# A change to a kernel

A Trainium2 kernel in Tile. Each change is traced through the code before it is run; then its result is given, and at the end why.

## The inputs

From the reference program:

~~~python
D_MODEL = 2048
BATCH = 1
SEQ = 256
DEPTH = 1
MIX_WIDTH = D_MODEL
ATTN_WIDTH = MIX_WIDTH // 2
CONV_WIDTH = MIX_WIDTH - ATTN_WIDTH
DIFF_HEAD_DIM = 64
DIFF_V_DIM = 2 * DIFF_HEAD_DIM
N_DIFF_HEADS = ATTN_WIDTH // DIFF_V_DIM
IN_COLS = 3 * ATTN_WIDTH + 2 * CONV_WIDTH
CONV_KERNEL = 31
D_FF = 5632
ROPE_THETA = 10000.0
Q_BLOCK = 128
RMS_EPS = 1e-6
LN_EPS = 1e-5
FFN_RESIDUAL_WEIGHT = 0.5
N_MOD = 9
POS_OFFSET_MAX = 1024
kernel_name = 'hybrid_diffattn_conformer_macaron_block'
_drawn_inputs = setup_inputs
def setup_inputs(seed: int = 0) -> dict:
    key = jax.random.key(seed)
    ks = jax.random.split(key, 32)
    f32 = jnp.float32
    D, F, L = D_MODEL, D_FF, DEPTH
    def nrm(k, shape, s):
        return jax.random.normal(k, shape, f32) * s
    gate_offset = jnp.repeat(jnp.tile(jnp.array([0.0, 0.0, 1.0], f32), 3), D)
    positions = (jnp.arange(SEQ, dtype=jnp.int32)[None, :]
                 + jax.random.randint(ks[2], (BATCH, 1), 0, POS_OFFSET_MAX, dtype=jnp.int32))
    return {
        'x': nrm(ks[0], (BATCH, SEQ, D), 1.0),
        'c': nrm(ks[1], (BATCH, D), 1.0),
        'positions': positions,
        'w_ada': nrm(ks[3], (L, D, N_MOD * D), 0.1 * D ** -0.5),
        'b_ada': nrm(ks[4], (L, N_MOD * D), 0.02) + gate_offset,
        'ffn1_norm': 1.0 + nrm(ks[5], (L, D), 0.02),
        'ffn1_w_gu': nrm(ks[6], (L, D, 2 * F), D ** -0.5),
        'ffn1_w_down': nrm(ks[7], (L, F, D), F ** -0.5),
        'mix_norm': 1.0 + nrm(ks[8], (L, D), 0.02),
        'w_in': nrm(ks[9], (L, D, IN_COLS), D ** -0.5),
        'q_norm': 1.0 + nrm(ks[10], (L, DIFF_HEAD_DIM), 0.02),
        'k_norm': 1.0 + nrm(ks[11], (L, DIFF_HEAD_DIM), 0.02),
        'lambda_q1': nrm(ks[12], (L, DIFF_HEAD_DIM), 0.1),
        'lambda_k1': nrm(ks[13], (L, DIFF_HEAD_DIM), 0.1),
        'lambda_q2': nrm(ks[14], (L, DIFF_HEAD_DIM), 0.1),
        'lambda_k2': nrm(ks[15], (L, DIFF_HEAD_DIM), 0.1),
        'subln': 1.0 + nrm(ks[16], (L, DIFF_V_DIM), 0.02),
        'conv_w': nrm(ks[17], (L, CONV_KERNEL, CONV_WIDTH), CONV_KERNEL ** -0.5),
        'conv_b': nrm(ks[18], (L, CONV_WIDTH), 0.02),
        'conv_ln_g': 1.0 + nrm(ks[19], (L, CONV_WIDTH), 0.02),
        'conv_ln_b': nrm(ks[20], (L, CONV_WIDTH), 0.02),
        'w_out': nrm(ks[21], (L, MIX_WIDTH, D), MIX_WIDTH ** -0.5),
        'ffn2_norm': 1.0 + nrm(ks[22], (L, D), 0.02),
        'ffn2_w_gu': nrm(ks[23], (L, D, 2 * F), D ** -0.5),
        'ffn2_w_down': nrm(ks[24], (L, F, D), F ** -0.5),
    }
def setup_inputs(seed=0):
    import zlib
    import numpy as np
    out = dict(_drawn_inputs(seed))
    spreads = {}
    factors = {'ffn1_norm': 5.569,
     'mix_norm': 3.45,
     'q_norm': 6.116,
     'k_norm': 6.576,
     'lambda_q2': 200.0,
     'subln': 155.055,
     'conv_b': 14.206,
     'conv_ln_g': 179.092,
     'conv_ln_b': 186.564,
     'ffn2_norm': 29.802,
     'lambda_q1': 3.284}
    for name, (base, spread) in spreads.items():
        noise = np.random.default_rng([zlib.crc32(name.encode()), seed]).standard_normal(out[name].shape)
        drawn = base * np.exp(spread * noise) if base else spread * noise
        out[name] = __import__('jax').numpy.asarray(drawn.astype(out[name].dtype))
    for name, factor in factors.items():
        out[name] = (out[name] * factor).astype(out[name].dtype)
    return out
~~~

## The kernel

This version passes the check below.

~~~python
from collections import deque
from contextlib import ExitStack, nullcontext
import numpy as np
import concourse.bass as bass
import concourse.tile as tile
from concourse import mybir
from concourse._compat import with_exitstack
F32 = mybir.dt.float32
F32R = mybir.dt.float32r
BF16 = mybir.dt.bfloat16
I32 = mybir.dt.int32
AF = mybir.ActivationFunctionType
ALU = mybir.AluOpType
AX = mybir.AxisListType
P = 128
D = 2048
S = 256
NT = 2
KT = 16
F = 5632
NCH = 22
NFT = 44
H = 8
DH = 64
CK = 31
UNITS = 3
ADA_OUT = 0.8
PRE = 3
DVE_COLS = 4
TAPS = 7
RMS_EPS = 1e-6
LN_EPS = 1e-5
LAM_INIT = 0.8 - 0.6 * float(np.exp(-0.3 * 0))
NEG = -1e30
_COLS = {}
def _cols():
    pos = 0
    for name, n in (("bada", 144), ("n1", 16), ("nm", 16), ("n2", 16), ("convw", 8 * CK), ("convb", 8),
                    ("lng", 8), ("lnb", 8), ("subln", 1), ("qn", DH), ("kn", DH), ("lam", 4 * DH),
                    ("inv", 32), ("ident", P), ("mask", P)):
        _COLS[name] = (pos, n)
        pos += n
    return pos
NCOLS = _cols()
@with_exitstack
def block_kernel(ctx: ExitStack, tc: tile.TileContext, x_in, c_in, pos_in, w_ada, small, w_gu1, w_dn1,
                 w_in, w_out, w_gu2, w_dn2, out):
    nc = tc.nc
    const = ctx.enter_context(tc.tile_pool(name="const", bufs=1))
    blkp = ctx.enter_context(tc.tile_pool(name="blkp", bufs=32))
    rawp = ctx.enter_context(tc.tile_pool(name="rawp", bufs=4))
    whp = ctx.enter_context(tc.tile_pool(name="whp", bufs=4))
    wlp = ctx.enter_context(tc.tile_pool(name="wlp", bufs=4))
    tmpp = ctx.enter_context(tc.tile_pool(name="tmpp", bufs=6))
    smp = ctx.enter_context(tc.tile_pool(name="smp", bufs=8))
    dramp = ctx.enter_context(tc.tile_pool(name="dramp", bufs=1, space=bass.MemoryType.DRAM))
    accp = ctx.enter_context(tc.tile_pool(name="accp", bufs=6, space=bass.MemoryType.PSUM))
    tpp = ctx.enter_context(tc.tile_pool(name="tpp", bufs=2, space=bass.MemoryType.PSUM))
    uid = [0]
    def nm(s):
        uid[0] += 1
        return f"{s}_{uid[0]}"
    def blk(shape, dtype=F32):
        return blkp.tile(shape, dtype, tag="blk", name=nm("blk"))
    def tmp(shape, dtype=F32):
        return tmpp.tile(shape, dtype, tag="tmp", name=nm("tmp"))
    def sm(shape, tag="sm"):
        return smp.tile(shape, F32, tag=tag, name=nm(tag))
    def acc_tile(shape=(P, 512)):
        return accp.tile(list(shape), F32, tag="acc", name=nm("acc"))
    def tp_tile(shape=(P, 512)):
        return tpp.tile(list(shape), F32, tag="tp", name=nm("tp"))
    c_bc = const.tile([P, D], F32, name="c_bc")
    c_row = [blk([1, 1024]) for _ in range(2)]
    ones_r = tmp([1, P])
    nc.gpsimd.memset(ones_r, 1.0)
    for i in range(2):
        nc.sync.dma_start(out=c_row[i], in_=c_in[:, i * 1024:(i + 1) * 1024])
        for j in range(2):
            pc = acc_tile()
            nc.tensor.matmul(pc, ones_r, c_row[i][:, j * 512:(j + 1) * 512], start=True, stop=True)
            o = (2 * i + j) * 512
            nc.scalar.activation(out=c_bc[:, o:o + 512], in_=pc, func=AF.Silu)
    cst = const.tile([P, NCOLS], F32, name="cst")
    pos_i = const.tile([P, NT], I32, name="pos_i")
    def col(name):
        p0, n = _COLS[name]
        return cst[:, p0:p0 + n]
    ident = col("ident")
    identb = const.tile([P, P], BF16, name="identb")
    maskb = const.tile([P, P], BF16, name="maskb")
    half = const.tile([P, 8], F32, name="half")
    nc.gpsimd.memset(half, -0.5)
    def rstd_of(ss, n, count, eps):
        nc.vector.tensor_scalar(out=ss, in0=ss, scalar1=1.0 / count, scalar2=eps, op0=ALU.mult, op1=ALU.add)
        nc.gpsimd.tensor_tensor(out=ss, in0=ss, in1=half[:, :n], op=ALU.pow)
    bg = deque()
    def fill(n):
        while n > 0 and bg:
            bg.popleft()()
            n -= 1
    def drain():
        while bg:
            bg.popleft()()
    ada_cols = {}
    def ada(j):
        g = j // 8
        if j % 8 == 0:
            ada_cols[g] = const.tile([P, 8], F32, name=f"ada{g}")
        raw = rawp.tile([P, D], F32, tag="raw", name=nm("raw"))
        nc.sync.dma_start(out=raw, in_=w_ada[j])
        nc.vector.tensor_tensor_reduce(out=raw, in0=raw, in1=c_bc, scale=1.0, scalar=0.0, op0=ALU.mult,
                                       op1=ALU.add, accum_out=ada_cols[g][:, j % 8:j % 8 + 1])
        if j % 2 == 1:
            p0, o = _COLS["bada"][0] + j - 1, j % 8 - 1
            nc.vector.tensor_add(out=ada_cols[g][:, o:o + 2], in0=ada_cols[g][:, o:o + 2], in1=cst[:, p0:p0 + 2])
    ada_next = [0]
    credit = [0.0]
    def ada_until(j):
        while ada_next[0] < j:
            ada(ada_next[0])
            ada_next[0] += 1
    def ada_share(r, limit):
        credit[0] += r
        while credit[0] >= 1.0:
            credit[0] -= 1.0
            if ada_next[0] < limit:
                ada(ada_next[0])
                ada_next[0] += 1
    mods = {}
    scales = const.tile([P, 3 * KT], F32, name="scales")
    def modulation(base, k, norm):
        if (base, k) not in mods:
            j = base + 2 * k
            a = ada_cols[j // 8]
            G = scales[:, base // 3 + k:base // 3 + k + 1]
            nc.vector.scalar_tensor_tensor(out=G, in0=a[:, j % 8:j % 8 + 1], scalar=1.0, in1=col(norm)[:, k:k + 1],
                                           op0=ALU.add, op1=ALU.mult)
            mods[base, k] = (G, a[:, j % 8 + 1:j % 8 + 2])
        return mods[base, k]
    def gate(base, scale):
        g = sm([P, KT], "gate")
        for i in range(2):
            nc.vector.tensor_scalar(out=g[:, 8 * i:8 * i + 8], in0=ada_cols[base // 8 + i], scalar1=scale,
                                    scalar2=None, op0=ALU.mult)
        tp = tp_tile()
        nc.tensor.transpose(tp[:KT, :P], g, ident)
        row = tmp([KT, P])
        nc.scalar.copy(out=row, in_=tp[:KT, :P])
        line = dramp.tile([KT, P], F32, name=nm("gate_line"))
        nc.sync.dma_start(out=line, in_=row)
        res = []
        for pr in range(2):
            b = blk([P, 2, 512])
            src = line[8 * pr:8 * pr + 8, :].rearrange("k p -> (k p)").partition_broadcast(P)
            nc.sync.dma_start(out=b.rearrange("p a b -> p (a b)"), in_=src)
            res += [b[:, 0, :], b[:, 1, :]]
        return res
    def w_tile(src, held=False):
        raw = rawp.tile([P, 4, 512], F32, tag="raw", name=nm("raw"))
        nc.sync.dma_start(out=raw, in_=src.rearrange("p (k n) -> p k n", k=4))
        parts = []
        for h in range(2):
            hi = blk([P, 2, 512], F32R) if held else whp.tile([P, 2, 512], F32R, tag="whi", name=nm("whi"))
            nc.scalar.copy(out=hi, in_=raw[:, 2 * h:2 * h + 2, :])
            lo = blk([P, 2, 512], F32R) if held else wlp.tile([P, 2, 512], F32R, tag="wlo", name=nm("wlo"))
            nc.vector.tensor_sub(out=lo, in0=raw[:, 2 * h:2 * h + 2, :], in1=hi.bitcast(F32))
            parts.append((hi, lo))
        return lambda j: (parts[j // 2][0][:, j % 2, :], parts[j // 2][1][:, j % 2, :])
    def mm3(acc, a, w, start, stop):
        ah, al = a
        wh, wl = w
        nc.tensor.matmul(acc, ah, wh, start=start, stop=False)
        nc.tensor.matmul(acc, ah, wl, start=False, stop=False)
        nc.tensor.matmul(acc, al, wh, start=False, stop=stop)
    def mm_tile(accs, w, act, k0, start, stop, ts=(0, 1)):
        for j in range(4):
            for t in ts:
                mm3(accs[t], act(k0 + j, t), w(j), start and j == 0, stop and j == 3)
    def split_from_psum(tp, hi, lo):
        nc.scalar.copy(out=hi, in_=tp)
        nc.vector.tensor_sub(out=lo, in0=tp, in1=hi.bitcast(F32))
    x = []
    def square_sum(n, t, dst, vec=False):
        q = tmp([P, 512])
        if vec:
            nc.vector.tensor_tensor_reduce(out=q, in0=x[n][:, t, :], in1=x[n][:, t, :], scale=1.0, scalar=0.0,
                                           op0=ALU.mult, op1=ALU.add, accum_out=dst[:, t, n:n + 1])
            return
        nc.scalar.activation(out=q, in_=x[n][:, t, :], func=AF.Square, accum_out=dst[:, t, n:n + 1])
    class Norm:
        def __init__(self, base, norm, ss_, dve_cols=2):
            self.base, self.norm, self.ss, self.dve_cols = base, norm, ss_, dve_cols
            self.r = [None] * NT
            self.hh, self.hl = [None] * 4, [None] * 4
            self.done = set()
        def rstd(self, t):
            r = sm([P, 1], "rstd")
            nc.vector.tensor_reduce(out=r, in_=self.ss[:, t, :], axis=AX.X, op=ALU.add)
            rstd_of(r, 1, D, RMS_EPS)
            self.r[t] = r
        def begin(self, kb, t, vec):
            if self.r[t] is None:
                self.rstd(t)
            if self.hh[kb] is None:
                self.hh[kb], self.hl[kb] = blk([P, 4, S], F32R), blk([P, 4, S], F32R)
            xn = tmp([P, 512])
            if vec:
                nc.vector.tensor_scalar(out=xn, in0=x[kb][:, t, :], scalar1=self.r[t], scalar2=None, op0=ALU.mult)
            else:
                nc.scalar.activation(out=xn, in_=x[kb][:, t, :], func=AF.Identity, scale=self.r[t])
            tp = tp_tile((P, 4, P))
            for j in range(4):
                nc.tensor.transpose(tp[:, j, :], xn[:, j * P:(j + 1) * P], ident)
            return tp, tmp([P, 4, P])
        def tile(self, st_, kb, t, j):
            tp, hf = st_
            G, SH = modulation(self.base, 4 * kb + j, self.norm)
            hi = self.hh[kb][:, j, t * P:(t + 1) * P]
            nc.vector.tensor_scalar(out=hf[:, j, :], in0=tp[:, j, :], scalar1=G, scalar2=SH, op0=ALU.mult,
                                    op1=ALU.add)
            nc.scalar.copy(out=hi, in_=hf[:, j, :])
            self.last = nc.vector.tensor_sub(out=self.hl[kb][:, j, t * P:(t + 1) * P], in0=hf[:, j, :],
                                             in1=hi.bitcast(F32))
        def piece(self, kb, t, fine=False):
            if (kb, t) in self.done:
                return
            self.done.add((kb, t))
            st_ = self.begin(kb, t, fine)
            if fine:
                for j in range(4):
                    self.tile(st_, kb, t, j)
                return
            tp, hf = st_
            hi = self.hh[kb][:, :, t * P:(t + 1) * P]
            lo = self.hl[kb][:, :, t * P:(t + 1) * P]
            for j in range(4):
                G, SH = modulation(self.base, 4 * kb + j, self.norm)
                if j < self.dve_cols:
                    nc.vector.tensor_scalar(out=hf[:, j, :], in0=tp[:, j, :], scalar1=G, scalar2=SH, op0=ALU.mult,
                                            op1=ALU.add)
                else:
                    nc.scalar.activation(out=hf[:, j, :], in_=tp[:, j, :], func=AF.Identity, scale=G, bias=SH)
            nc.scalar.copy(out=hi, in_=hf)
            nc.vector.tensor_sub(out=lo, in0=hf, in1=hi.bitcast(F32))
        def act(self, k, t):
            sl_ = (slice(None), k % 4, slice(t * P, (t + 1) * P))
            return self.hh[k // 4][sl_], self.hl[k // 4][sl_]
    HOLD = 3
    HOLD_DN = 2
    def ffn(st, w_gu, w_dn, gate_base, ada_a, ada_b, nxt, n_a2):
        base = st.base
        act = st.act
        parts = [None] * NCH
        last_part = [None]
        def stage_a(c, w, accs, ts):
            mm_tile(accs, w, act, 0, True, True, ts)
            if parts[c] is None:
                parts[c] = blk([P, NT, 512])
            for t in ts:
                last_part[0] = nc.scalar.copy(out=parts[c][:, t, :], in_=accs[t])
        def pieces(after=None):
            for kb in range(1, 4 if after else 3):
                if ada_next[0] >= base + 8 * kb + 8:
                    with tc.issue_after(after.ins) if after else nullcontext():
                        for t in range(NT):
                            st.piece(kb, t)
        if not st.done:
            sts = [st.begin(0, t, True) for t in range(NT)]
            accs, ws = [[acc_tile() for _ in range(NT)] for _ in range(3)], []
            for j in range(4):
                ada_until(base + 2 * j + 2)
                if j < 3:
                    ws.append(w_tile(w_gu[j, 0], True))
                for t in range(NT):
                    st.done.add((0, t))
                    st.tile(sts[t], 0, t, j)
            for j in range(4):
                for c in range(3):
                    for t in range(NT):
                        mm3(accs[c][t], act(j, t), ws[c](j), j == 0, j == 3)
            for c in range(3):
                parts[c] = blk([P, NT, 512])
                for t in range(NT):
                    nc.scalar.copy(out=parts[c][:, t, :], in_=accs[c][t])
        else:
            first = [(c, w_tile(w_gu[c, 0], c > 0), [acc_tile() for _ in range(NT)]) for c in range(3)]
            for t in range(NT):
                for c, w, accs in first:
                    stage_a(c, w, accs, (t,))
            with tc.issue_after(st.last.ins):
                ada_share(ada_a[0] * 3, ada_a[1])
        for c in range(3, NCH):
            w = w_tile(w_gu[c, 0])
            stage_a(c, w, [acc_tile() for _ in range(NT)], (0, 1))
            ada_share(ada_a[0], ada_a[1])
            pieces()
        start_of = [1] * NCH
        for c in range(3, 3 + n_a2):
            ada_until(base + 16)
            pieces(last_part[0])
            w = w_tile(w_gu[c, 1])
            accs = [acc_tile() for _ in range(NT)]
            mm_tile(accs, w, act, 4, True, True)
            for t in range(NT):
                nc.vector.tensor_add(out=parts[c][:, t, :], in0=accs[t], in1=parts[c][:, t, :])
            ada_share(ada_a[0], ada_a[1])
            start_of[c] = 2
        aT = [None] * NCH
        def finish(c, accs):
            p = parts[c]
            tp = tp_tile((P, 2, S))
            for t in range(NT):
                nc.vector.tensor_add(out=p[:, t, :], in0=accs[t], in1=p[:, t, :])
                nc.scalar.activation(out=p[:, t, :256], in_=p[:, t, :256], func=AF.Silu)
                nc.vector.tensor_mul(out=p[:, t, 256:], in0=p[:, t, :256], in1=p[:, t, 256:])
                for i in range(2):
                    nc.tensor.transpose(tp[:, i, t * P:(t + 1) * P], p[:, t, 256 + i * P:256 + (i + 1) * P], ident)
            a = blk([P, 2, 2, S], F32R)
            split_from_psum(tp, a[:, 0], a[:, 1])
            aT[c] = a
        groups = [[0, 1, 2]] + [[c] for c in range(3, NCH)]
        pend = []
        for g in groups:
            accs = {c: [acc_tile() for _ in range(NT)] for c in g}
            for pc in range(start_of[g[0]], 4):
                ada_until(base + 8 * pc + 8)
                pieces(last_part[0])
                for c in g:
                    w = w_tile(w_gu[c, pc])
                    mm_tile(accs[c], w, act, 4 * pc, pc == start_of[c], pc == 3)
                    if len(g) > 1:
                        ada_share(ada_a[0], ada_a[1])
                        pieces(last_part[0])
                    else:
                        ada_share(ada_b[0], ada_b[1])
                    if pc == start_of[c]:
                        while pend:
                            finish(*pend.pop(0))
            for c in g:
                pend.append((c, accs[c]))
        def a_act(k, t):
            a = aT[k // 2]
            return a[:, 0, k % 2, t * P:(t + 1) * P], a[:, 1, k % 2, t * P:(t + 1) * P]
        gbc = None
        def evac(n, accs, ts=(0, 1)):
            for t in ts:
                m = tmp([P, 512])
                nc.vector.tensor_mul(out=m, in0=accs[t], in1=gbc[n])
                nc.vector.tensor_add(out=x[n][:, t, :], in0=x[n][:, t, :], in1=m)
                if nxt is None:
                    nc.sync.dma_start(out=out[t * P:(t + 1) * P, n * 512:(n + 1) * 512], in_=x[n][:, t, :])
                else:
                    square_sum(n, t, nxt.ss)
        prev = None
        for n in range(4):
            accs = [acc_tile() for _ in range(NT)]
            held = []
            for pc in range(11):
                hold = n == 3 and pc >= 11 - HOLD_DN
                w = w_tile(w_dn[n, pc], hold and pc == 10)
                ada_share(ada_b[0], ada_b[1])
                if hold:
                    held.append((pc, w))
                    continue
                mm_tile(accs, w, a_act, 4 * pc, pc == 0, pc == 10)
                if pc == 0:
                    while pend:
                        finish(*pend.pop(0))
                    if prev is not None:
                        evac(*prev)
                        prev = None
                if n == 0 and pc == 6 and nxt is norm_m:
                    attention_constants()
                if n == 0 and pc == 2:
                    ada_until(gate_base + 16)
                    gbc = gate(gate_base, 0.5)
            if held:
                if nxt is not None:
                    ada_until(nxt.base + 32)
                for t in range(NT):
                    for pc, w in held:
                        mm_tile(accs, w, a_act, 4 * pc, pc == 0, pc == 10, (t,))
                    evac(n, accs, (t,))
                    if nxt is not None:
                        nxt.piece(0, t, True)
            prev = (n, accs)
    gcs = {}
    nlam = const.tile([P, 1], F32, name="nlam")
    sl = const.tile([P, 1], F32, name="sl")
    lsum = const.tile([P, 2], F32, name="lsum")
    def attention_constants():
        nc.vector.tensor_copy(out=identb, in_=ident)
        nc.vector.tensor_copy(out=maskb, in_=col("mask"))
        pos_f = const.tile([P, NT], F32, name="pos_f")
        nc.vector.tensor_copy(out=pos_f, in_=pos_i)
        ang = const.tile([P, NT, 32], F32, name="ang")
        for t in range(NT):
            nc.vector.tensor_scalar(out=ang[:, t, :], in0=col("inv"), scalar1=pos_f[:, t:t + 1], scalar2=None,
                                    op0=ALU.mult)
        trig = tmp([P, 2, NT, 32])
        two_pi = 2.0 * np.pi
        pieces, rest = [], two_pi
        for bits in (5, 13, 21):
            v = float(np.floor(rest * 2.0 ** bits) / 2.0 ** bits)
            pieces.append(v)
            rest -= v
        pieces.append(float(np.float32(rest)))
        magic = 1.5 * 2.0 ** 23
        for i, (quarter, shift) in enumerate(((0.25, np.pi / 2), (0.0, 0.0))):
            kq = tmp([P, NT, 32])
            nc.vector.tensor_scalar(out=kq, in0=ang, scalar1=1.0 / two_pi, scalar2=quarter, op0=ALU.mult, op1=ALU.add)
            nc.vector.tensor_scalar(out=kq, in0=kq, scalar1=magic, scalar2=None, op0=ALU.add)
            nc.vector.tensor_scalar(out=kq, in0=kq, scalar1=-magic, scalar2=None, op0=ALU.add)
            r = trig[:, i]
            src = ang
            for v in pieces:
                nc.vector.scalar_tensor_tensor(out=r, in0=kq, scalar=-v, in1=src, op0=ALU.mult, op1=ALU.add)
                src = r
            if shift:
                nc.vector.tensor_scalar(out=r, in0=r, scalar1=shift, scalar2=None, op0=ALU.add)
            nc.vector.tensor_scalar(out=r, in0=r, scalar1=3.1415925, scalar2=-3.1415925, op0=ALU.min, op1=ALU.max)
        nc.scalar.activation(out=trig, in_=trig, func=AF.Sin)
        for name, sc in (("qn", 0.125), ("kn", 1.0)):
            g = col(name)
            gc = const.tile([P, NT, DH], F32, name=f"gc_{name}")
            gs = const.tile([P, NT, DH], F32, name=f"gs_{name}")
            for t in range(NT):
                for h2 in range(2):
                    o = slice(32 * h2, 32 * h2 + 32)
                    r = slice(32 - 32 * h2, 64 - 32 * h2)
                    nc.vector.scalar_tensor_tensor(out=gc[:, t, o], in0=trig[:, 0, t, :], scalar=sc, in1=g[:, o],
                                                   op0=ALU.mult, op1=ALU.mult)
                    nc.vector.scalar_tensor_tensor(out=gs[:, t, o], in0=trig[:, 1, t, :], scalar=sc if h2 else -sc,
                                                   in1=g[:, r], op0=ALU.mult, op1=ALU.mult)
            gcs[name] = (gc, gs)
        lam_p = col("lam")
        for i in range(2):
            lt = tmp([P, DH])
            nc.vector.tensor_tensor_reduce(out=lt, in0=lam_p[:, 2 * i * DH:(2 * i + 1) * DH],
                                           in1=lam_p[:, (2 * i + 1) * DH:(2 * i + 2) * DH], scale=1.0, scalar=0.0,
                                           op0=ALU.mult, op1=ALU.add, accum_out=lsum[:, i:i + 1])
        nc.vector.tensor_scalar(out=sl, in0=col("subln"), scalar1=1.0 - LAM_INIT, scalar2=None, op0=ALU.mult)
    norm1 = Norm(0, "n1", sm([P, NT, 4], "ss"))
    norm_m = Norm(48, "nm", sm([P, NT, 4], "ss"), DVE_COLS)
    norm2 = Norm(96, "n2", sm([P, NT, 4], "ss"))
    for n in range(4):
        b = blk([P, NT, 512])
        nc.sync.dma_start(out=b, in_=x_in[:, n * 512:(n + 1) * 512].rearrange("(t p) n -> p t n", p=P))
        x.append(b)
        for t in range(NT):
            square_sum(n, t, norm1.ss, t == 1)
    nc.sync.dma_start(out=cst, in_=small)
    nc.sync.dma_start(out=pos_i, in_=pos_in)
    ffn(norm1, w_gu1, w_dn1, 32, (0.78, 32), (0.67, 96), norm_m, 5)
    st = norm_m
    act = st.act
    upad = [None] * 4
    ytile = [blk([P, 4, S]) for _ in range(2)]
    def conv_tap(cc, i, j):
        ct = 2 * cc + i
        y = ytile[ct // 4][:, ct % 4, :]
        p0 = _COLS["convw"][0] + ct * CK + j
        w = cst[:, p0:p0 + 1]
        u = upad[cc][:, i, j:j + S]
        if j == 0:
            b0 = _COLS["convb"][0] + ct
            nc.scalar.activation(out=y, in_=u, func=AF.Identity, scale=w, bias=cst[:, b0:b0 + 1])
        else:
            nc.vector.scalar_tensor_tensor(out=y, in0=u, scalar=w, in1=y, op0=ALU.mult, op1=ALU.add)
    def conv_chunk(cc, accs):
        tp = tp_tile((P, 2, S))
        for t in range(NT):
            sg = tmp([P, 256])
            nc.scalar.activation(out=sg, in_=accs[t][:, 256:], func=AF.Sigmoid)
            u = tmp([P, 256])
            nc.vector.tensor_mul(out=u, in0=accs[t][:, :256], in1=sg)
            for i in range(2):
                nc.tensor.transpose(tp[:, i, t * P:(t + 1) * P], u[:, i * P:(i + 1) * P], ident)
        ub = blk([P, 2, S + CK - 1])
        nc.gpsimd.memset(ub[:, :, :CK - 1], 0.0)
        nc.scalar.copy(out=ub[:, :, CK - 1:], in_=tp)
        upad[cc] = ub
        for j in range(CK):
            for i in range(2):
                bg.append(lambda i=i, j=j: conv_tap(cc, i, j))
    qT, kz, vv, rq_of = {}, {}, {}, {}
    def qk_chunk(name, g, accs):
        gc, gs = gcs["qn" if name == "q" else "kn"]
        if name == "q":
            dst = blk([P, 4, S])
            qT[g] = dst
        else:
            dst = [blk([P, 4, S]) for _ in range(2)]
            nc.gpsimd.memset(dst[0][DH:, :, :], 0.0)
            nc.gpsimd.memset(dst[1][:DH, :, :], 0.0)
            kz[g] = dst
        for t in range(NT):
            a3 = accs[t].rearrange("p (h d) -> p h d", d=DH)
            sq = tmp([P, 8, DH])
            rs = sm([P, 8], "rs8")
            for i in range(8):
                nc.scalar.activation(out=sq[:, i, :], in_=a3[:, i, :], func=AF.Square, accum_out=rs[:, i:i + 1])
            rstd_of(rs, 8, DH, RMS_EPS)
            if name == "q":
                rq_of[g, t] = rs
            A = tmp([P, 8, DH])
            nc.vector.tensor_mul(out=A, in0=a3, in1=gc[:, t, :].unsqueeze(1).to_broadcast([P, 8, DH]))
            B = tmp([P, 8, DH])
            for h2 in range(2):
                o = slice(32 * h2, 32 * h2 + 32)
                r = slice(32 - 32 * h2, 64 - 32 * h2)
                nc.vector.tensor_mul(out=B[:, :, o], in0=a3[:, :, r],
                                     in1=gs[:, t, o].unsqueeze(1).to_broadcast([P, 8, 32]))
            nc.vector.tensor_add(out=A, in0=A, in1=B)
            if name == "k":
                for i in range(8):
                    nc.scalar.activation(out=A[:, i, :], in_=A[:, i, :], func=AF.Identity, scale=rs[:, i:i + 1])
            tp = tp_tile((P, 4, P))
            Af = A.rearrange("p h d -> p (h d)")
            for i in range(4):
                nc.tensor.transpose(tp[:, i, :], Af[:, i * P:(i + 1) * P], ident)
            ts = slice(t * P, (t + 1) * P)
            if name == "q":
                nc.scalar.copy(out=dst[:, :, ts], in_=tp)
            else:
                nc.scalar.copy(out=dst[0][:DH, :, ts], in_=tp[:DH])
                nc.scalar.copy(out=dst[1][DH:, :, ts], in_=tp[DH:])
    def v_chunk(g, accs):
        v = blk([P, NT, 512])
        for t in range(NT):
            nc.scalar.copy(out=v[:, t, :], in_=accs[t])
        vv[g] = v
    mh, ml = [None] * 4, [None] * 4
    avs = {}
    aTs_of = {}
    def attn_probs(g, qb, hh_):
        nk = qb + 1
        sc = acc_tile((P, 2, S))
        for m in range(2):
            for kb in range(nk):
                o = sc[:, m, kb * P:(kb + 1) * P]
                nc.tensor.matmul(o, qT[g][:, hh_, qb * P:(qb + 1) * P], kz[g][m][:, hh_, kb * P:(kb + 1) * P],
                                 start=True, stop=kb != qb)
                if kb == qb:
                    nc.tensor.matmul(o, identb, maskb, start=False, stop=True)
        nmax = sm([P, 2], "nmax")
        nc.vector.tensor_reduce(out=nmax, in_=sc[:, :, :nk * P], axis=AX.X, op=ALU.max, negate=True)
        rq = rq_of[g, qb][:, 2 * hh_:2 * hh_ + 2]
        nc.vector.tensor_mul(out=nmax, in0=nmax, in1=rq)
        pr = tmp([P, 2, S])
        sums = sm([P, 2], "sums")
        for m in range(2):
            nc.scalar.activation(out=pr[:, m, :nk * P], in_=sc[:, m, :nk * P], func=AF.Exp, bias=nmax[:, m:m + 1],
                                 scale=rq[:, m:m + 1], accum_out=sums[:, m:m + 1])
        nc.vector.reciprocal(out=sums, in_=sums)
        nc.vector.tensor_mul(out=sums[:, 1:2], in0=sums[:, 1:2], in1=nlam)
        nc.scalar.activation(out=pr[:, 1, :nk * P], in_=pr[:, 1, :nk * P], func=AF.Identity, scale=sums[:, 1:2])
        nc.vector.scalar_tensor_tensor(out=pr[:, 0, :nk * P], in0=pr[:, 0, :nk * P], scalar=sums[:, 0:1],
                                       in1=pr[:, 1, :nk * P], op0=ALU.mult, op1=ALU.add)
        tp = tp_tile((P, 2, P))
        for kb in range(nk):
            nc.tensor.transpose(tp[:, kb, :], pr[:, 0, kb * P:(kb + 1) * P], ident)
        if hh_ == 0:
            aTs_of[g, qb] = blk([P, 4, 2, P])
        nc.scalar.copy(out=aTs_of[g, qb][:, hh_, :nk, :], in_=tp[:, :nk, :])
    def attn_av(g, qb, hh_):
        nk = qb + 1
        aTs = aTs_of[g, qb][:, hh_]
        if hh_ == 0:
            avs[(g, qb)] = acc_tile((P, 4, P))
        av = avs[(g, qb)]
        for kb in range(nk):
            nc.tensor.matmul(av[:, hh_, :], aTs[:, kb, :], vv[g][:, kb, hh_ * P:(hh_ + 1) * P],
                             start=kb == 0, stop=kb == nk - 1)
        if hh_ == 3:
            sq = tmp([P, 4, P])
            rs = sm([P, 4], "rs4")
            for i in range(4):
                nc.scalar.activation(out=sq[:, i, :], in_=av[:, i, :], func=AF.Square, accum_out=rs[:, i:i + 1])
            rstd_of(rs, 4, 2 * DH, RMS_EPS)
            on = tmp([P, 4, P])
            for i in range(4):
                nc.scalar.activation(out=on[:, i, :], in_=av[:, i, :], func=AF.Identity, scale=rs[:, i:i + 1])
            tp2 = tp_tile((P, 4, P))
            for i in range(4):
                nc.tensor.transpose(tp2[:, i, :], on[:, i, :], ident)
            if mh[g] is None:
                mh[g], ml[g] = blk([P, 4, S], F32R), blk([P, 4, S], F32R)
            ts = slice(qb * P, (qb + 1) * P)
            hi = mh[g][:, :, ts]
            nc.scalar.activation(out=hi, in_=tp2, func=AF.Identity, scale=sl)
            nc.vector.scalar_tensor_tensor(out=ml[g][:, :, ts], in0=tp2, scalar=sl, in1=hi.bitcast(F32),
                                           op0=ALU.mult, op1=ALU.subtract)
    def conv_ln():
        ones = tmp([P, 1])
        nc.gpsimd.memset(ones, 1.0 / 1024.0)
        def channel_mean(src):
            m = tp_tile((P, NT))
            for t in range(NT):
                for ct in range(8):
                    nc.tensor.matmul(m[:, t:t + 1], src[ct // 4][:, ct % 4, t * P:(t + 1) * P], ones,
                                     start=ct == 0, stop=ct == 7)
            return m
        def spread(v):
            r = tp_tile((P, S))
            for t in range(NT):
                nc.tensor.transpose(r[:, t * P:(t + 1) * P], v[:, t:t + 1].to_broadcast([P, P]), ident)
            return r
        mv = sm([P, NT], "rv")
        nc.vector.tensor_copy(out=mv, in_=channel_mean(ytile))
        mean = spread(mv)
        sqs = []
        for b in range(2):
            nc.vector.tensor_sub(out=ytile[b], in0=ytile[b], in1=mean.unsqueeze(1).to_broadcast([P, 4, S]))
            q = blk([P, 4, S])
            nc.scalar.activation(out=q, in_=ytile[b], func=AF.Square)
            sqs.append(q)
        rv = sm([P, NT], "rv")
        nc.vector.tensor_scalar(out=rv, in0=channel_mean(sqs), scalar1=LN_EPS, scalar2=None, op0=ALU.add)
        nc.gpsimd.tensor_tensor(out=rv, in0=rv, in1=half[:, :NT], op=ALU.pow)
        rs = spread(rv)
        for b in range(2):
            nc.vector.tensor_mul(out=ytile[b], in0=ytile[b], in1=rs.unsqueeze(1).to_broadcast([P, 4, S]))
            g0, b0 = _COLS["lng"][0] + 4 * b, _COLS["lnb"][0] + 4 * b
            for i in range(4):
                nc.scalar.activation(out=ytile[b][:, i, :], in_=ytile[b][:, i, :], func=AF.Silu,
                                     scale=cst[:, g0 + i:g0 + i + 1], bias=cst[:, b0 + i:b0 + i + 1])
            mh[2 + b], ml[2 + b] = blk([P, 4, S], F32R), blk([P, 4, S], F32R)
            nc.scalar.copy(out=mh[2 + b], in_=ytile[b])
            nc.vector.tensor_sub(out=ml[2 + b], in0=ytile[b], in1=mh[2 + b].bitcast(F32))
    kinds = [("q", 0), ("k", 0), ("q", 1), ("k", 1), ("v", 0), ("v", 1)]
    probs, avq = deque(), deque()
    def finish_mix(ci, accs):
        if ci < 4:
            conv_chunk(ci, accs)
            return
        kind, g = kinds[ci - 4]
        if kind == "v":
            v_chunk(g, accs)
            avq.extend((g, qb, h_) for qb in range(2) for h_ in range(4))
        else:
            qk_chunk(kind, g, accs)
            if kind == "k":
                if g == 0:
                    nc.scalar.activation(out=lsum, in_=lsum, func=AF.Exp)
                    nc.vector.tensor_sub(out=nlam, in0=lsum[:, 1:2], in1=lsum[:, 0:1])
                    nc.vector.tensor_scalar(out=nlam, in0=nlam, scalar1=-LAM_INIT, scalar2=None, op0=ALU.add)
                probs.extend((g, qb, h_) for qb in range(2) for h_ in range(4))
    pend = []
    first = [(c, w_tile(w_in[c, 0], c > 0), [acc_tile() for _ in range(NT)]) for c in range(HOLD)]
    for t in range(NT):
        for c, w, accs in first:
            mm_tile(accs, w, act, 0, True, False, (t,))
    for ci in range(10):
        p0 = 1 if ci < HOLD else 0
        accs = first[ci][2] if ci < HOLD else [acc_tile() for _ in range(NT)]
        for pc in range(p0, 4):
            for t in range(NT):
                st.piece(pc, t)
            w = w_tile(w_in[ci, pc], ci == 0 and pc <= PRE)
            mm_tile(accs, w, act, 4 * pc, pc == 0, pc == 3)
            if pc == p0:
                while pend:
                    finish_mix(*pend.pop(0))
            fill(TAPS)
            for _ in range(UNITS):
                if probs:
                    attn_probs(*probs.popleft())
                if avq:
                    attn_av(*avq.popleft())
        pend.append((ci, accs))
    while pend:
        finish_mix(*pend.pop(0))
    while probs:
        attn_probs(*probs.popleft())
    drain()
    while avq:
        attn_av(*avq.popleft())
    conv_ln()
    gbc = gate(80, 1.0)
    def m_act(k, t):
        return mh[k // 4][:, k % 4, t * P:(t + 1) * P], ml[k // 4][:, k % 4, t * P:(t + 1) * P]
    def evac_out(n, accs, ts=(0, 1)):
        for t in ts:
            m = tmp([P, 512])
            nc.vector.tensor_mul(out=m, in0=accs[t], in1=gbc[n])
            nc.vector.tensor_add(out=x[n][:, t, :], in0=x[n][:, t, :], in1=m)
            square_sum(n, t, norm2.ss)
    accs = {}
    def out_tile(n, pc, start, stop, held=False):
        w = w_tile(w_out[n, pc], held)
        if start:
            accs[n] = [acc_tile() for _ in range(NT)]
        if held:
            return w
        mm_tile(accs[n], w, m_act, 4 * pc, start, stop)
        ada_share(ADA_OUT, 112)
    for pc in range(4):
        for n in range(3):
            out_tile(n, pc, pc == 0, pc == 3)
    held = []
    out_tile(3, 0, True, False)
    for pc in range(1, 4):
        held.append((pc, out_tile(3, pc, False, False, True)))
    for n in range(3):
        evac_out(n, accs[n])
    ada_until(104)
    for t in range(NT):
        for pc, w in held:
            mm_tile(accs[3], w, m_act, 4 * pc, False, pc == 3, (t,))
        evac_out(3, accs[3], (t,))
        norm2.piece(0, t, True)
    ffn(norm2, w_gu2, w_dn2, 128, (0.78, 128), (0.5, 144), None, 3)
def _f(a):
    return np.ascontiguousarray(a)
def _layout(inputs):
    g = {k: np.asarray(v) for k, v in inputs.items()}
    def cols(v, n):
        return v.reshape(n, P).T
    order = []
    for sh, sc, gt in ((0, 1, 2), (3, 4, 5), (6, 7, 8)):
        for k in range(KT):
            order += [(sc, k), (sh, k)]
        order += [(gt, k) for k in range(KT)]
    rows = [m * KT + k for m, k in order]
    w_ada = g["w_ada"][0].T.reshape(144, P, D)[rows]
    b_ada = g["b_ada"][0].reshape(144, P)[rows].T
    def rep(v):
        return np.broadcast_to(v.reshape(1, -1), (P, v.size))
    inv = (10000.0 ** (-np.arange(0, DH, 2, dtype=np.float64) / DH)).astype(np.float32)
    mask = np.where(np.arange(P)[None, :] <= np.arange(P)[:, None], 0.0, NEG).astype(np.float32)
    conv_w = g["conv_w"][0].T.reshape(8, P, CK).transpose(1, 0, 2).reshape(P, 8 * CK)
    parts = {
        "bada": b_ada, "n1": cols(g["ffn1_norm"][0], 16), "nm": cols(g["mix_norm"][0], 16),
        "n2": cols(g["ffn2_norm"][0], 16), "convw": conv_w, "convb": cols(g["conv_b"][0], 8),
        "lng": cols(g["conv_ln_g"][0], 8), "lnb": cols(g["conv_ln_b"][0], 8), "subln": cols(g["subln"][0], 1),
        "qn": rep(g["q_norm"][0]), "kn": rep(g["k_norm"][0]),
        "lam": rep(np.concatenate([g["lambda_q1"][0], g["lambda_k1"][0], g["lambda_q2"][0], g["lambda_k2"][0]])),
        "inv": rep(inv), "ident": np.eye(P, dtype=np.float32), "mask": mask,
    }
    small = np.concatenate([parts[n] for n in _COLS], axis=1)
    def tiles(w, cols_list):
        k = w.shape[0]
        w4 = w.reshape(k // 512, 4, P, -1)
        res = np.empty((len(cols_list), k // 512, P, 4, 512), w.dtype)
        for i, cl in enumerate(cols_list):
            o = 0
            for a, b in cl:
                res[i, :, :, :, o:o + b - a] = w4[..., a:b].transpose(0, 2, 1, 3)
                o += b - a
        return res.reshape(len(cols_list), k // 512, P, 2048)
    gu = [[(256 * c, 256 * c + 256), (F + 256 * c, F + 256 * c + 256)] for c in range(NCH)]
    dn = [[(512 * n, 512 * n + 512)] for n in range(4)]
    wi = [[(3072 + 256 * c, 3328 + 256 * c), (4096 + 256 * c, 4352 + 256 * c)] for c in range(4)]
    for m, hg in ((0, 0), (1, 0), (0, 1), (1, 1), (2, 0), (2, 1)):
        wi.append([(1024 * m + 512 * hg, 1024 * m + 512 * hg + 512)])
    return {
        "x": _f(g["x"][0]), "c": _f(g["c"]), "positions": _f(g["positions"][0].reshape(NT, P).T),
        "w_ada": _f(w_ada), "small": _f(small),
        "w_gu1": tiles(g["ffn1_w_gu"][0], gu), "w_dn1": tiles(g["ffn1_w_down"][0], dn),
        "w_in": tiles(g["w_in"][0], wi), "w_out": tiles(g["w_out"][0], dn),
        "w_gu2": tiles(g["ffn2_w_gu"][0], gu), "w_dn2": tiles(g["ffn2_w_down"][0], dn),
    }
def kernel(**inputs):
    import concourse.bacc as bacc
    from concourse.bass_utils import run_bass_kernel_spmd
    nc = bacc.Bacc("TRN2", target_bir_lowering=False, num_devices=1, dynamic_dma_scratch_size=1024)
    arrays, args = {}, []
    for name, a in _layout(inputs).items():
        arrays[f"in_{name}_dram"] = a
        args.append(nc.dram_tensor(f"in_{name}_dram", a.shape, mybir.dt.from_np(a.dtype), kind="ExternalInput").ap())
    o = nc.dram_tensor("out_0_dram", (S, D), F32, kind="ExternalOutput").ap()
    with tile.TileContext(nc) as tc:
        block_kernel(tc, *args, o)
    r = run_bass_kernel_spmd(nc, [arrays], core_ids=[0])
    return r.results[0]["out_0_dram"].reshape(1, S, D)
~~~

## The check

Each version is built for the chip and then run in the instruction-level simulator with its race detector on. The run must end, and the outputs must be finite and agree with the reference within bounds. A version can fail by a data race, a semaphore race, a deadlock, NaN or inf, wrong values, a read of memory that it has not written, or a refusal by the build. The simulator fills memory that was never written with NaN and refuses most reads of bytes that still belong to an earlier tile. Tile gives a tile its slot at its first write; tiles of one tag take their slots in the order in which the code first writes them, while other ready work may be reordered; a deadlock over slots is found when the kernel is built.

## Change 1, to the kernel above

~~~diff
--- before.py
+++ after.py
@@ -27,6 +27,8 @@
 ADA_OUT = 0.8
 PRE = 3
 DVE_COLS = 4
+AHEAD = 3
+EXT = (1,) * 3 + (2,) * 3 + (3,) * 5
 TAPS = 7
 RMS_EPS = 1e-6
 LN_EPS = 1e-5
@@ -35,9 +37,9 @@
 _COLS = {}
 def _cols():
     pos = 0
-    for name, n in (("bada", 144), ("n1", 16), ("nm", 16), ("n2", 16), ("convw", 8 * CK), ("convb", 8),
-                    ("lng", 8), ("lnb", 8), ("subln", 1), ("qn", DH), ("kn", DH), ("lam", 4 * DH),
-                    ("inv", 32), ("ident", P), ("mask", P)):
+    for name, n in (("bada", 144), ("ident", P), ("n1", 16), ("nm", 16), ("n2", 16), ("convw", 8 * CK),
+                    ("convb", 8), ("lng", 8), ("lnb", 8), ("subln", 1), ("qn", DH), ("kn", DH), ("lam", 4 * DH),
+                    ("inv", 32), ("mask", P)):
         _COLS[name] = (pos, n)
         pos += n
     return pos
@@ -156,27 +158,31 @@
             nc.sync.dma_start(out=b.rearrange("p a b -> p (a b)"), in_=src)
             res += [b[:, 0, :], b[:, 1, :]]
         return res
-    def w_tile(src, held=False):
+    w_dma = [None]
+    def w_tile(src, held=False, ks=(0, 4)):
+        k0, n = ks[0], ks[1] - ks[0]
         raw = rawp.tile([P, 4, 512], F32, tag="raw", name=nm("raw"))
-        nc.sync.dma_start(out=raw, in_=src.rearrange("p (k n) -> p k n", k=4))
-        parts = []
-        for h in range(2):
+        w_dma[0] = nc.sync.dma_start(out=raw[:, :n, :], in_=src.rearrange("p (k n) -> p k n", k=4)[:, k0:k0 + n, :])
+        views = {}
+        for h in range(0, n, 2):
+            m = min(2, n - h)
             hi = blk([P, 2, 512], F32R) if held else whp.tile([P, 2, 512], F32R, tag="whi", name=nm("whi"))
-            nc.scalar.copy(out=hi, in_=raw[:, 2 * h:2 * h + 2, :])
+            nc.scalar.copy(out=hi[:, :m, :], in_=raw[:, h:h + m, :])
             lo = blk([P, 2, 512], F32R) if held else wlp.tile([P, 2, 512], F32R, tag="wlo", name=nm("wlo"))
-            nc.vector.tensor_sub(out=lo, in0=raw[:, 2 * h:2 * h + 2, :], in1=hi.bitcast(F32))
-            parts.append((hi, lo))
-        return lambda j: (parts[j // 2][0][:, j % 2, :], parts[j // 2][1][:, j % 2, :])
+            nc.vector.tensor_sub(out=lo[:, :m, :], in0=raw[:, h:h + m, :], in1=hi[:, :m, :].bitcast(F32))
+            for j in range(m):
+                views[k0 + h + j] = (hi[:, j, :], lo[:, j, :])
+        return lambda j: views[j]
     def mm3(acc, a, w, start, stop):
         ah, al = a
         wh, wl = w
         nc.tensor.matmul(acc, ah, wh, start=start, stop=False)
         nc.tensor.matmul(acc, ah, wl, start=False, stop=False)
         nc.tensor.matmul(acc, al, wh, start=False, stop=stop)
-    def mm_tile(accs, w, act, k0, start, stop, ts=(0, 1)):
-        for j in range(4):
+    def mm_tile(accs, w, act, k0, start, stop, ts=(0, 1), ks=(0, 4)):
+        for j in range(*ks):
             for t in ts:
-                mm3(accs[t], act(k0 + j, t), w(j), start and j == 0, stop and j == 3)
+                mm3(accs[t], act(k0 + j, t), w(j), start and j == ks[0], stop and j == ks[1] - 1)
     def split_from_psum(tp, hi, lo):
         nc.scalar.copy(out=hi, in_=tp)
         nc.vector.tensor_sub(out=lo, in0=tp, in1=hi.bitcast(F32))
@@ -248,41 +254,45 @@
             return self.hh[k // 4][sl_], self.hl[k // 4][sl_]
     HOLD = 3
     HOLD_DN = 2
-    def ffn(st, w_gu, w_dn, gate_base, ada_a, ada_b, nxt, n_a2):
+    def ffn(st, w_gu, w_dn, gate_base, ada_a, ada_b, nxt, n_a2, n_a3):
         base = st.base
         act = st.act
         parts = [None] * NCH
         last_part = [None]
-        def stage_a(c, w, accs, ts):
-            mm_tile(accs, w, act, 0, True, True, ts)
+        def stage_a(c, w, accs, ts, n=4):
+            mm_tile(accs, w, act, 0, True, True, ts, (0, n))
             if parts[c] is None:
                 parts[c] = blk([P, NT, 512])
             for t in ts:
                 last_part[0] = nc.scalar.copy(out=parts[c][:, t, :], in_=accs[t])
         def pieces(after=None):
-            for kb in range(1, 4 if after else 3):
+            for kb in range(1, 4 if after and not any(e < 4 for e in ext) else 3):
                 if ada_next[0] >= base + 8 * kb + 8:
                     with tc.issue_after(after.ins) if after else nullcontext():
                         for t in range(NT):
                             st.piece(kb, t)
+        begun = 4 * bool(st.done)
+        ext = [4] * NCH
         if not st.done:
             sts = [st.begin(0, t, True) for t in range(NT)]
-            accs, ws = [[acc_tile() for _ in range(NT)] for _ in range(3)], []
-            for j in range(4):
-                ada_until(base + 2 * j + 2)
-                if j < 3:
-                    ws.append(w_tile(w_gu[j, 0], True))
-                for t in range(NT):
-                    st.done.add((0, t))
-                    st.tile(sts[t], 0, t, j)
-            for j in range(4):
-                for c in range(3):
-                    for t in range(NT):
-                        mm3(accs[c][t], act(j, t), ws[c](j), j == 0, j == 3)
-            for c in range(3):
-                parts[c] = blk([P, NT, 512])
-                for t in range(NT):
-                    nc.scalar.copy(out=parts[c][:, t, :], in_=accs[c][t])
+            ws = []
+            for c in range(NCH + AHEAD):
+                if c < NCH:
+                    ext[c] = EXT[c] if c < len(EXT) else 4
+                    while begun < ext[c]:
+                        with tc.issue_after(w_dma[0].ins) if c else nullcontext():
+                            ada_until(base + 2 * begun + 2)
+                        for t in range(NT):
+                            st.done.add((0, t))
+                            st.tile(sts[t], 0, t, begun)
+                        begun += 1
+                    ws.append(w_tile(w_gu[c, 0], False, (0, ext[c])))
+                    with tc.issue_after(w_dma[0].ins):
+                        ada_share(ada_a[0] * ext[c] / 4, ada_a[1])
+                if c >= AHEAD:
+                    cc = c - AHEAD
+                    stage_a(cc, ws[cc], [acc_tile() for _ in range(NT)], (0, 1), ext[cc])
+                    pieces()
         else:
             first = [(c, w_tile(w_gu[c, 0], c > 0), [acc_tile() for _ in range(NT)]) for c in range(3)]
             for t in range(NT):
@@ -290,22 +300,33 @@
                     stage_a(c, w, accs, (t,))
             with tc.issue_after(st.last.ins):
                 ada_share(ada_a[0] * 3, ada_a[1])
-        for c in range(3, NCH):
-            w = w_tile(w_gu[c, 0])
-            stage_a(c, w, [acc_tile() for _ in range(NT)], (0, 1))
-            ada_share(ada_a[0], ada_a[1])
-            pieces()
-        start_of = [1] * NCH
+            for c in range(3, NCH):
+                w = w_tile(w_gu[c, 0])
+                stage_a(c, w, [acc_tile() for _ in range(NT)], (0, 1))
+                ada_share(ada_a[0], ada_a[1])
+                pieces()
+        def segments(c, first, last):
+            left = [(0, (ext[c], 4))] if first == 0 and ext[c] < 4 else []
+            return left + [(pc, (0, 4)) for pc in range(max(first, 1), last)]
+        start_of = [0] * NCH
         for c in range(3, 3 + n_a2):
-            ada_until(base + 16)
+            upto = 2 if c < 3 + n_a2 - n_a3 else 3
+            ada_until(base + 8 * upto)
+            if nxt is norm_m and c == 3:
+                with tc.issue_after(w_dma[0].ins):
+                    nc.sync.dma_start(out=cst[:, first_cols:], in_=small[:, first_cols:])
+                    nc.sync.dma_start(out=pos_i, in_=pos_in)
             pieces(last_part[0])
-            w = w_tile(w_gu[c, 1])
             accs = [acc_tile() for _ in range(NT)]
-            mm_tile(accs, w, act, 4, True, True)
+            seg = segments(c, 0, upto)
+            for i, (pc, ks) in enumerate(seg):
+                w = w_tile(w_gu[c, pc], False, ks)
+                mm_tile(accs, w, act, 4 * pc, i == 0, i == len(seg) - 1, (0, 1), ks)
+            ext[c] = 4
             for t in range(NT):
                 nc.vector.tensor_add(out=parts[c][:, t, :], in0=accs[t], in1=parts[c][:, t, :])
             ada_share(ada_a[0], ada_a[1])
-            start_of[c] = 2
+            start_of[c] = upto
         aT = [None] * NCH
         def finish(c, accs):
             p = parts[c]
@@ -323,18 +344,19 @@
         pend = []
         for g in groups:
             accs = {c: [acc_tile() for _ in range(NT)] for c in g}
-            for pc in range(start_of[g[0]], 4):
+            for i, (pc, ks) in enumerate(segments(g[0], start_of[g[0]], 4)):
                 ada_until(base + 8 * pc + 8)
                 pieces(last_part[0])
                 for c in g:
-                    w = w_tile(w_gu[c, pc])
-                    mm_tile(accs[c], w, act, 4 * pc, pc == start_of[c], pc == 3)
+                    w = w_tile(w_gu[c, pc], False, ks)
+                    mm_tile(accs[c], w, act, 4 * pc, i == 0, pc == 3, (0, 1), ks)
+                    ext[c] = 4
                     if len(g) > 1:
                         ada_share(ada_a[0], ada_a[1])
                         pieces(last_part[0])
                     else:
                         ada_share(ada_b[0], ada_b[1])
-                    if pc == start_of[c]:
+                    if i == 0:
                         while pend:
                             finish(*pend.pop(0))
             for c in g:
@@ -450,9 +472,9 @@
         x.append(b)
         for t in range(NT):
             square_sum(n, t, norm1.ss, t == 1)
-    nc.sync.dma_start(out=cst, in_=small)
-    nc.sync.dma_start(out=pos_i, in_=pos_in)
-    ffn(norm1, w_gu1, w_dn1, 32, (0.78, 32), (0.67, 96), norm_m, 5)
+    first_cols = _COLS["nm"][0]
+    nc.sync.dma_start(out=cst[:, :first_cols], in_=small[:, :first_cols])
+    ffn(norm1, w_gu1, w_dn1, 32, (0.78, 32), (0.67, 96), norm_m, 8, 2)
     st = norm_m
     act = st.act
     upad = [None] * 4
@@ -711,7 +733,7 @@
             mm_tile(accs[3], w, m_act, 4 * pc, False, pc == 3, (t,))
         evac_out(3, accs[3], (t,))
         norm2.piece(0, t, True)
-    ffn(norm2, w_gu2, w_dn2, 128, (0.78, 128), (0.5, 144), None, 3)
+    ffn(norm2, w_gu2, w_dn2, 128, (0.78, 128), (0.5, 144), None, 3, 0)
 def _f(a):
     return np.ascontiguousarray(a)
 def _layout(inputs):
~~~

### Trace

1. Hunks in order.
- Constants: `AHEAD = 3`; `EXT` has 11 entries, 1,1,1,2,2,2,3,3,3,3,3.
- `_cols`: `ident` moves behind `bada`; column offsets in `cst` change.
- `w_tile`: loads k-rows `ks` only; one "whi" and one "wlo" tile per pair of rows; records `w_dma`.
- `mm_tile`: loops over `ks`; start and stop follow its ends.
- `ffn` head: `stage_a` takes `n`; `pieces` depends on `ext`; new look-ahead loop with unheld weights (pools `rawp`, `whp`, `wlp`, 4 slots each; "acc", 6 slots; "blk", 32).
- The `range(3, NCH)` loop moves into the `else`; `segments`; `start_of` starts at 0; late DMA of `cst[:, first_cols:]` and `pos_i`.
- Group loop runs over `segments`.
- First DMA loads only `cst[:, :first_cols]`; `ffn` calls gain `n_a3` (2 and 0).

2. Layout. `small` is built by `[parts[n] for n in _COLS]`, so host and kernel share the new order. `bada` 0..143, `ident` 144..271, `n1` 272..287, so `first_cols` = 288. Is anything past 288 read before the late DMA at `c == 3`? Up to there the readers are `ada` (`bada`), the transposes in `begin` (`ident`) and `modulation(0, k, "n1")`, all below 288. `nm`, `inv`, `mask` and `pos_i` are first read in `attention_constants` and `nxt.piece`, in the down projection, traced after that DMA. `first_cols` is assigned before `ffn(norm1, ...)` is called, so the closure resolves.

3. `w_tile` with partial rows. For `ks=(0,1)`: `raw[:, :1]` is written, `hi[:, :1]` and `lo[:, :1]` are written, `views` holds key 0. For `(0,3)`: h=0 gives keys 0 and 1, h=2 gives key 2, using two tiles per tag. For `(1,4)`: keys 1, 2, 3. `mm_tile` asks only for `range(*ks)`, so no unwritten row is read.

4. Slot demand in the look-ahead loop. `ws.append(w_tile(w_gu[c, 0], False, (0, ext[c])))` runs three chunks before `stage_a(cc, ...)`. Tiles per tag: chunks 0..5 take one each (whi 0..5), chunks 6 onward take two each (chunk 6: whi 6, 7; chunk 7: 8, 9; chunk 8: 10, 11; chunk 9: 12, 13). Four slots exist. Tile n needs the release of tile n-4, which comes after the matmuls that read it.
- c=3: whi 0..3 are written, four slots, then `stage_a(0)` frees whi 0.
- c=4: whi 4 takes that slot; `stage_a(1)` frees whi 1.
- c=5: whi 5 takes it; `stage_a(2)` frees whi 2.
- c=6: whi 6 takes the slot of whi 2. Whi 7 needs whi 3, which is freed by the matmuls of `stage_a(3)`, traced later in this trip.
So from c=6 on, a write precedes in code the reader that frees its slot. This alone is no cycle: ready work may be reordered, and the matmuls of chunk 3 need whi/wlo 3, `act(0..1)` and two "acc" slots.

5. Does the "acc" tag close a cycle? Chunk cc uses acc 2cc and 2cc+1 (after four `pc` tiles already released). They need chunk cc-3's accumulators released by `nc.scalar.copy(out=parts[c][:, t, :], in_=accs[t])`. That copy is the first write of a "blk" tile, a different tag from "whi". Dependency chain for whi 13 (chunk 9, h=2): needs whi 9 released, so chunk 7's matmuls, so acc of chunk 4 evacuated and whi 8, 9 written. Every link points to a lower chunk. At the last load, c=21, the second tile needs chunk 19's matmuls, which need chunk 16's evacuation. The evacuation copy of chunk 16 is traced at c=19, before the whi copies of c=21, so it need not overtake a blocked whi copy on ScalarE.

6. Does the "blk" order tie the evacuation to later work? Blk first writes in the loop: `hh[0]`, `hl[0]` at c=0, `parts[cc]`, and `hh/hl[1..2]` from `pieces()`. `parts[cc]` traced after a piece's `hh[kb]` must wait for it, and that piece needs ada rows, which need "raw" slots.

7. The "raw" tag, four slots, shared by weight loads and ada rows, written in code order. A weight raw is released only when its last whi/wlo is written. Credit per chunk is 0.78·ext/4: cumulative 0.585 after c=2, 1.755 after c=5, 4.68 after c=10, then +0.78 each, 13.26 after c=21. `ada_until` adds two rows at c=0, 3, 6, 11, eight in all. `ada_next` = 8 + floor(credit) from c=11. It reaches 16 when credit ≥ 8: c=11 5.46, 12 6.24, 13 7.02, 14 7.80, 15 8.58. So `pieces()` runs kb=1 in trip c=15, after `stage_a(12)`; 24 is never reached here (21 at the end).

8. Test the piece at c=15. `hh[1]` first write (fine=False) follows all four `modulation` calls, k=4..7, needing ada rows up to 15. Row 15's raw is traced after W15. Raw sequence near it: W11, a12, W12, a13, W13, a14, W14, W15, a15 (floor 5 at c=11 gives next 13, so a12; c=12 a13; c=13 a14; c=14 none; c=15 a15). With four slots, a15 needs the tile four back, a14, released: a14, W14, W15 precede it with W13 before, so four back from a15 is W13 (a15-1 W15, -2 W14, -3 a14, -4 W13); a14 frees quickly too, so any free slot suffices. a14's write needs W12 or a13 released. With a14 done, the held raws are at most W13, W14, W15, leaving one slot for a15, provided W12 is released. W12's release needs chunk 10's matmuls, so `parts[7]`, traced before `hh[1]`. `parts[13]` waits on `hh[1]`, and chunk 16's matmuls are the first that need it. No cycle.

9. The activation tiles. `st.tile(..., begun=3)` at c=11 needs rows 10, 11, traced after W10, with an `issue_after` edge to W10's DMA on the same queue. It is needed first by chunk 11. W10's write needs older raws freed through chunks ≤ 8, which use `act(0..2)` only. `begun=2` at c=6 follows W5 and is first needed by chunk 6. The two "tp" slots are held by `sts` until tile 3 is read; no other tp is traced before c=15. Acyclic again. The index check: `ada_until(2*begun+2)` is a lower bound, and `modulation` needs rows 2k, 2k+1, whose bias add happens at odd j ≤ 2k+1.

10. Contraction coverage, FFN1. `n_a2=8`: c=3..8 `upto=2`, c=9,10 `upto=3`. `segments(c, 0, upto)` adds the leftover `(0,(ext,4))`, then `ext[c]=4`. For c=9, `ada_until(24)` then `pieces` covers kb=1,2. Group [0,1,2]: all have ext 1; the segment list is built once from `ext[0]` before mutation: (0,(1,4)), 1, 2, 3. After segment 0, all ext are 4, so `pieces(last_part[0])` includes kb=3 once `ada_until(32)` runs at pc=3, before the matmul. Chunks 3..10 resume at `start_of`; 11..21 run pc 1..3. Start on `i == 0`, stop on `pc == 3`. Each k-row is summed once.

11. FFN2. `st.done` is non-empty, `ext` is all 4, `upto=2`, segments reduce to the earlier ranges; `nxt` is None, so no late DMA.

12. Blk count at the FFN1 peak: x 4, hh/hl 8, parts 22 would be 34 against 32. Resolution: kb=3 is withheld while any ext < 4, and before that 4+6+22 = 32. `hh[3]`, `hl[3]` are first written in group [0,1,2] at pc=3, when chunks 3..10 have been extended but no `finish` has run: the first runs in group [3], after group 0's pc=3 matmuls, which read `hh[3]`. All 22 parts, x, and hh/hl 1..2 are live, read later by work ordered after. Parts[0..2] are freed only by `finish`, needing those matmuls; `hh[0]` is freed after segment 0 of chunks 0..2, its last readers, which precede. That frees two slots for `hh[3]`, `hl[3]`, and this is the purpose of the `ext` guard. Total stays 32. In `finish`, `a` needs a slot; `parts[c]` is released after the transposes into `tp`, before `a` is written.

13. Weighing. No unwritten read, missing row or illegal operand was found. The riskiest new access is the whi/wlo write from c=6 on, whose slot is freed by later-traced matmuls; the chain always descends in chunk number, and the blk limit is closed by `not any(e < 4 for e in ext)`. A slot deadlock at build is the main residual risk. The forecast is a pass.

Verdict before the run: it passes the check (chance of passing: 62 in 100).

### Result

The version read memory that it had not written, or went out of bounds.

~~~text
RuntimeError: Attempt to read data for sbuf tensor ada11_5496 (id: 882) accessed memory that's partially uninitialized
~~~

## Trying a fix

The message names `ada11`, the tile for rows 88 to 95. `gate(80, 1.0)` reads it whole, with no `ada_until(96)` before it, so the count rests on credit. Recounted: the new head reaches row count 18 with 13.26 credits, since the `ada_until` calls add only five rows. The group `[0, 1, 2]` ends at 32 rows and 28.86 credits. Later chunks give 12 + 2 + 33 shares, the down projection 44: 91 × 0.67 + 0.86 = 61.83, so `ada_next` stops at 93. Columns 5 to 7 stay unwritten and row 92 lacks its bias. Before, 96 shares sufficed; `n_a2` = 8 and `upto` 3 removed five. A repair must guarantee 96 rows. A bound straight after the first `ffn` does that whatever the rates. The other gates already have bounds.

~~~diff
--- before.py
+++ after.py
@@ -476,4 +476,5 @@
     nc.sync.dma_start(out=cst[:, :first_cols], in_=small[:, :first_cols])
     ffn(norm1, w_gu1, w_dn1, 32, (0.78, 32), (0.67, 96), norm_m, 8, 2)
+    ada_until(96)
     st = norm_m
     act = st.act
~~~

Rows 93 to 95 are now traced before the mixing stage, and the odd rows 93 and 95 add both missing bias pairs, so `gate(80, 1.0)` finds every column written. The three rows take `raw` slots freed by the last down-projection splits and ada rows, and need no new "blk" or PSUM slot. The build had already passed with a similar order. What remains is a wrong value or another short count in the second `ffn`, whose row needs all have `ada_until` bounds. Chance of passing: 90 in 100.

The patched version passed the check.

The run confirms that rows 88 to 95 are written before `gate(80, 1.0)` reads them; the patched version was not run on a chip. The patch cures the fault. It gives up the paced spread of rows 93 to 95: they are traced together, ahead of the mixing weights. Another place to mend is `gate`, where `ada_until(base + 16)` would bind the rows to their reader.

## Why change 1 failed

The rule comes from the code and the message: a row exists only once `ada(j)` has been traced, and a read of unwritten bytes such as `gate`'s is refused. The nearest bound before the reader, `ada_until(nxt.base + 32)`, guarantees only 80 rows.

In the passing kernel only the pace protected the rest: from row 32, 96 × 0.67 = 64.32.

By the code, a chip would be harmed too (not run): stale SBUF bytes would gate output columns 1664..2047, and the gate of columns 1536..1663 (row 92) would lack its bias.

The trace in hindsight. No step visited `gate(80, 1.0)`. Step 10 ran `n_a2=8` only for coverage ("Each k-row is summed once") and missed that each segment moved out of the single groups loses its 0.67 share. Step 13's "No unwritten read" assumed that the ada stream still reached 96.

Other false steps:
- Step 7: "`ada_until` adds two rows at c=0, 3, 6, 11, eight in all". It adds 2, 2, 1, 0, so from c=6 on `ada_next` = 5 + floor(credit). That reaches 16 at c=19, not c=15, and ends at 18, not 21. Step 8's raw sequence falls with it, and of the "hh/hl[1..2]" that step 6 places in this loop only `hh[1]` and `hl[1]` are written there.
- Step 9: `begun=3` needs rows 6 and 7, both traced by c=8, not "10, 11" traced after W10; its `ada_until(8)` adds nothing.
- Steps 10 and 12: row count 32 is reached during pc=2, so `hh[3]` is first written there.

The slot deadlock named as the residual risk did not occur: the patched version keeps the look-ahead loop and builds.

To carry over. When a change alters the trip counts of loops that pace a background producer by fractional credit (`ada_share`), recount the producer's position at every later reader, including those outside the diff. A reader with neither an earlier `ada_until` that covers its rows nor a test such as `if ada_next[0] >= base + 8 * kb + 8` is protected only by that count.
